# A change to a kernel

A Trainium2 kernel in Tile for eight cores. Each change is traced through the code before it is run; then its result is given, and at the end why.

## The inputs

From the reference program:

~~~python
D_MODEL = 1024
BATCH = 1
SEQ = 1024
DEPTH = 2
N_MIXERS = 2
N_LRU_LAYERS = (DEPTH + 1) // 2
N_SB_LAYERS = DEPTH // 2
LRU_HEADS = max(4, D_MODEL // 64)
LRU_BLOCK = max(16, (((4 * D_MODEL) // 3) // LRU_HEADS) // 16 * 16)
LRU_WIDTH = LRU_HEADS * LRU_BLOCK
LRU_C = 8.0
CONV_WIDTH = 4
SB_HEAD_DIM = 64
SB_HEADS = max(4, D_MODEL // SB_HEAD_DIM)
SB_WIDTH = SB_HEADS * SB_HEAD_DIM
Q_BLOCK = 128
RMS_EPS = 1e-6
kernel_name = "hybrid_rglru_stickbreaking_trunk"
_drawn_inputs = setup_float32
def setup_float32(seed: int = 0) -> dict:
    key = jax.random.key(0)
    ks = jax.random.split(key, 12)
    f32 = jnp.float32
    x = jax.random.normal(ks[0], (BATCH, SEQ, D_MODEL), f32)
    norm_g = 1.0 + 0.02 * jax.random.normal(ks[1], (DEPTH, D_MODEL), f32)
    final_norm_g = 1.0 + 0.02 * jax.random.normal(ks[2], (D_MODEL,), f32)
    lru_w_in = jax.random.normal(ks[3], (N_LRU_LAYERS, D_MODEL, 2 * LRU_WIDTH), f32) * D_MODEL ** -0.5
    lru_conv_w = jax.random.normal(ks[4], (N_LRU_LAYERS, CONV_WIDTH, LRU_WIDTH), f32) * CONV_WIDTH ** -0.5
    lru_conv_b = 0.01 * jax.random.normal(ks[5], (N_LRU_LAYERS, LRU_WIDTH), f32)
    lru_w_gates = jax.random.normal(ks[6], (N_LRU_LAYERS, LRU_HEADS, LRU_BLOCK, 2 * LRU_BLOCK), f32) * LRU_BLOCK ** -0.5
    lru_b_gates = 0.01 * jax.random.normal(ks[7], (N_LRU_LAYERS, LRU_HEADS, 2 * LRU_BLOCK), f32)
    u = jax.random.uniform(ks[8], (N_LRU_LAYERS, LRU_WIDTH), f32, minval=0.9, maxval=0.999)
    a0 = u ** (1.0 / LRU_C)
    lru_lambda = jnp.log(a0) - jnp.log1p(-a0)
    lru_w_out = jax.random.normal(ks[9], (N_LRU_LAYERS, LRU_WIDTH, D_MODEL), f32) * LRU_WIDTH ** -0.5
    sb_w_in = jax.random.normal(ks[10], (N_SB_LAYERS, D_MODEL, 4 * SB_WIDTH), f32) * D_MODEL ** -0.5
    sb_w_out = jax.random.normal(ks[11], (N_SB_LAYERS, SB_WIDTH, D_MODEL), f32) * SB_WIDTH ** -0.5
    return {"x": x, "norm_g": norm_g, "final_norm_g": final_norm_g,
            "lru_w_in": lru_w_in, "lru_conv_w": lru_conv_w, "lru_conv_b": lru_conv_b,
            "lru_w_gates": lru_w_gates, "lru_b_gates": lru_b_gates, "lru_lambda": lru_lambda,
            "lru_w_out": lru_w_out, "sb_w_in": sb_w_in, "sb_w_out": sb_w_out}
def setup_float32(seed=0):
    import zlib
    import numpy as np
    out = dict(_drawn_inputs(seed))
    spreads = {}
    factors = {'norm_g': 3.594, 'final_norm_g': 2.784, 'lru_b_gates': 8.0}
    for name, (base, spread) in spreads.items():
        noise = np.random.default_rng([zlib.crc32(name.encode()), seed]).standard_normal(out[name].shape)
        drawn = base * np.exp(spread * noise) if base else spread * noise
        out[name] = __import__('jax').numpy.asarray(drawn.astype(out[name].dtype))
    for name, factor in factors.items():
        out[name] = (out[name] * factor).astype(out[name].dtype)
    return out
def setup_inputs():
    return {k: jnp.asarray(v).astype(jnp.bfloat16) for k, v in setup_float32(0).items()}
~~~

## The kernel

This version passes the check below.

~~~python
from concourse import mybir
import concourse.bass as bass
from concourse.libnrt import (
    TRN2_NUM_CORES_PER_NODE,
    PhysicalAddress,
    get_dma_mask_from_physical,
    logical_to_physical_core_id,
)
BF = mybir.dt.bfloat16
F32 = mybir.dt.float32
AF = mybir.ActivationFunctionType
OP = mybir.AluOpType
GROUPS = [list(range(8))]
ALL = ("core_a", "core_b", "hbm")
EPS = 1e-6
BIG = 30000.0
def input_shard_spec():
    return {
        "lru_conv_w": (None, None, ALL),
        "lru_conv_b": (None, ALL),
        "lru_w_gates": (None, ALL, None, None),
        "lru_b_gates": (None, ALL, None),
        "lru_lambda": (None, ALL),
    }
def kernel(tc, ins, outs):
    nc = tc.nc
    V, S, G, T, SY = nc.vector, nc.scalar, nc.gpsimd, nc.tensor, nc.sync
    out = outs[0][0]
    x = ins["x"][0]
    from contextlib import ExitStack
    es = ExitStack()
    with es:
        wp = es.enter_context(tc.sbuf_pool(name="wp", bufs=1))
        wo1 = wp.tile([128, 10, 1024], BF, name="wo1")
        wo2 = wp.tile([128, 8, 1024], BF, name="wo2")
        sbw = wp.tile([128, 8, 512], BF, name="sbw")
        sbr = sbw
        h2T = [[wp.tile([128, 8, 2, 128], BF, name=f"h2T{f}{i}") for i in range(2)] for f in range(2)]
        rB = [wp.tile([128, 8, 65], F32, name=f"rB{f}") for f in range(2)]
        rbo = [wp.tile([128, 65], F32, name=f"rbo{f}") for f in range(2)]
        vr = [wp.tile([128, 4], F32, name=f"vr{f}") for f in range(2)]
        x2b = [[wp.tile([128, 256], BF, name=f"x2b{f}{i}") for i in range(2)] for f in range(2)]
        h2o = [[wp.tile([128, 2, 128], BF, name=f"h2o{f}{i}") for i in range(2)] for f in range(2)]
        xown = wp.tile([128, 2, 512], BF, name="xown")
        x2 = [wp.tile([128, 512], F32, name=f"x2{f}") for f in range(2)]
        fg = wp.tile([128, 512], BF, name="fg")
        sel2 = wp.tile([128, 128], F32, name="sel2")
        yg = [wp.tile([80, 8, 2, 64], BF, name=f"yg{f}") for f in range(2)]
        og = [wp.tile([128, 8, 64], BF, name=f"og{c}") for c in range(2)]
        ob = [wp.tile([128, 512], BF, name=f"ob{c}") for c in range(2)]
        sq2 = wp.tile([128, 512], BF, name="sq2")
        ident = wp.tile([128, 128], BF, name="ident")
        identf = wp.tile([128, 128], F32, name="identf")
        negtri = wp.tile([128, 128], BF, name="negtri")
        selw = wp.tile([128, 255], BF, name="selw")
        ygr = [wp.tile([128, 5, 2, 64], BF, name=f"ygr{f}") for f in range(2)]
        ogr = [wp.tile([128, 8, 64], BF, name=f"ogr{c}") for c in range(2)]
        kA = wp.tile([128, 2, 1024], BF, name="kA")
        qA = wp.tile([128, 2, 1024], BF, name="qA")
        mhalf = wp.tile([128, 8], F32, name="mhalf")
        stat2 = wp.tile([128, 8], F32, name="stat2")
        prm = wp.tile([128, 28], F32, name="prm")
        prmb = wp.tile([128, 28], BF, name="prmb")
        lru = ExitStack()
        lp = lru.enter_context(tc.sbuf_pool(name="lp", bufs=1))
        psm = lru.enter_context(tc.psum_pool(name="psm", bufs=5))
        pst = lru.enter_context(tc.psum_pool(name="pst", bufs=3))
        xs = [lp.tile([128, 1024], BF, name=f"x{i}") for i in range(8)]
        xT = [lp.tile([128, 8, 512], BF, name=f"xT{i}") for i in range(2)]
        wir = [lp.tile([128, 8, 160], BF, name=f"wir{i}") for i in range(2)]
        wx = lp.tile([128, 8, 2, 128], BF, name="wx")
        wc = lp.tile([128, 8, 128], BF, name="wc")
        rstdB = [lp.tile([128, 512], F32, name=f"rstdB{i}") for i in range(2)]
        xbs = [lp.tile([80, 1040], BF, name=f"xbs{i}") for i in range(2)]
        xc = [lp.tile([96, 1024], BF, name=f"xc{i}") for i in range(2)]
        wg = lp.tile([96, 2, 160], BF, name="wg")
        praw = [lp.tile([n, 128], BF, name=f"praw{i}") for i, n in enumerate((8, 2, 10, 8))]
        L = lp.tile([80, 2], F32, name="L")
        m4L = lp.tile([80, 2], F32, name="m4L")
        p2L = lp.tile([80, 2], F32, name="p2L")
        diag = lp.tile([80, 8, 80], BF, name="diag")
        ssq = [lp.tile([128, 4], F32, name=f"ssq{i}") for i in range(2)]
        rs = [lp.tile([128, 4], F32, name=f"rs{i}") for i in range(2)]
        thg = [lp.tile([80, 512], BF, name=f"thg{h}") for h in range(2)]
        junk = lp.tile([128, 512], BF, name="junk")
        sqj = lp.tile([128, 1024], BF, name="sqj")
        def quad(name, dt):
            return [[lp.tile([80, 512], dt, name=f"{name}{h}{f}") for f in range(2)] for h in range(2)]
        thr, thi, av = quad("thr", F32), quad("thi", BF), quad("av", F32)
        Wv = thr
        sg, p1, qq = quad("sg", BF), quad("p1", BF), quad("qq", BF)
        gs = [[lp.tile([96, 512], BF, name=f"gs{h}{f}") for f in range(2)] for h in range(2)]
        hh, sW = quad("hh", BF), quad("sW", BF)
        def warm(n):
            pw = psm.tile([128, 512], F32, name="pw", tag="m")
            for _ in range(n):
                T.matmul(pw[:], lhsT=junk[:, 0:128], rhs=junk[:], start=True, stop=True)
        ms = ExitStack()
        ms.enter_context(tc.manual_schedule())
        V.memset(ident[:], 1.0)
        V.memset(praw[1][:], 0.0)
        V.memset(praw[2][:], 0.0)
        V.memset(junk[:], 0.0)
        S.dma_start(out=praw[1][0:2, 0:80], in_=ins["lru_lambda"][0].rearrange("(h p) -> h p", p=80))
        S.activation(L[:], junk[0:80, 0:2], AF.Softplus)
        for i in range(4):
            SY.dma_start(out=xs[i][:], in_=x[128 * i:128 * i + 128, :])
        SY.dma_start(out=praw[0][:], in_=ins["norm_g"][0].rearrange("(k p) -> k p", p=128))
        SY.dma_start(out=praw[2][0:8, 0:80], in_=ins["lru_conv_w"][0].rearrange("k (h p) -> (k h) p", p=80))
        SY.dma_start(out=praw[2][8:10, 0:80], in_=ins["lru_conv_b"][0].rearrange("(h p) -> h p", p=80))
        pid = G.partition_id()
        G.affine_select(out=ident[:], in_=ident[:], pattern=[[1, 128]], base=0, channel_multiplier=-1,
                        compare_op=OP.is_equal, fill=0.0)
        def load_wi(p):
            G.dma_start(out=wir[p][:, :, 0:160], in_=ins["lru_w_in"][0][:, bass.ds(pid * 160 + 1280 * p, 160)].rearrange("(k p) c -> p k c", p=128))
        load_wi(0)
        load_wi(1)
        G.memset(mhalf[:], -0.5)
        G.memset(xc[0][64:96], 1.0)
        G.memset(xc[1][64:96], 1.0)
        V.memset(wx[:, :, :, 80:96], 0.0)
        def selects():
            G.memset(negtri[:], -1.0)
            G.affine_select(out=negtri[:], in_=negtri[:], pattern=[[-1, 128]], base=0, channel_multiplier=1,
                            compare_op=OP.is_gt, fill=0.0)
            for h in range(2):
                rows = slice(64 - 64 * h, 96 - 64 * h)
                G.memset(kA[rows, h], -1.0)
                G.affine_select(out=kA[rows, h].rearrange("p (j s) -> p j s", s=128),
                                in_=kA[rows, h].rearrange("p (j s) -> p j s", s=128),
                                pattern=[[-1, 8], [0, 128]], base=0, channel_multiplier=1,
                                compare_op=OP.is_gt, fill=0.0)
        def load_sbw(w):
            G.dma_start(out=sbr[:, :, 128 * w:128 * w + 128],
                        in_=ins["sb_w_in"][0][:, bass.ds(pid * 128 + 1024 * w, 128)].rearrange("(k p) c -> p k c", p=128))
        V.tensor_copy(identf[:], ident[:])
        V.tensor_copy(sel2[:], ident[:])
        V.tensor_copy(sel2[0:64, 64:128], ident[0:64, 0:64])
        V.tensor_copy(sel2[64:128, 0:64], ident[64:128, 64:128])
        V.memset(xbs[0][:, 0:3], 0.0)
        V.memset(xbs[1][:, 0:3], 0.0)
        warm(5)
        def rsqrt(dst, src, n):
            V.tensor_scalar(out=src, in0=src, scalar1=1.0 / 1024.0, scalar2=EPS, op0=OP.mult, op1=OP.add)
            G.tensor_tensor(out=dst, in0=src, in1=mhalf[:, 0:n], op=OP.pow)
        def SQ(i):
            S.activation(sqj[:], xs[i][:], AF.Square, accum_out=ssq[i // 4][:, i % 4:i % 4 + 1])
        def TR(i):
            pt = pst.tile([128, 8, 128], BF, name="pt")
            for k in range(8):
                T.transpose(pt[:, k], xs[i][:, 128 * k:128 * k + 128], ident[:])
            V.tensor_copy(xT[i // 4][:, :, 128 * (i % 4):128 * (i % 4) + 128], pt[:])
        def BC(hf):
            pb = psm.tile([128, 512], F32, name="pb", tag="m")
            for i in range(4):
                T.matmul(pb[:, 128 * i:128 * i + 128], lhsT=rs[hf][:, i:i + 1].to_broadcast([128, 128]),
                         rhs=identf[:], start=True, stop=True)
            V.tensor_copy(rstdB[hf][:], pb[:])
        lhs = {(0, 0): lambda k: wx[:, k, 0, 0:80], (0, 1): lambda k: wx[:, k, 0, 0:112], (1, 0): lambda k: wx[:, k, 1],
               (1, 1): lambda k: wx[:, k, 1, 0:112], (2, 0): lambda k: wc[:, k], (2, 1): lambda k: wc[:, k]}
        rows = {(0, 0): 80, (0, 1): 112, (1, 0): 128, (1, 1): 112, (2, 0): 128, (2, 1): 128}
        def inproj(w, hf, bc=None, ps=None, ks=range(8)):
            if ps is None:
                ps = psm.tile([128, 512], F32, name="ps", tag="m")
            for k in ks:
                T.matmul(ps[0:rows[w, hf]], lhsT=lhs[w, hf](k), rhs=xT[hf][:, k], start=(k == 0), stop=(k == 7))
                if bc is not None and k == 5:
                    BC(bc)
            return ps
        def XBE(ps, h, f):
            V.tensor_tensor(out=xbs[h][:, 3 + 512 * f:3 + 512 * f + 512], in0=ps[0:80], in1=rstdB[f][0:80], op=OP.mult)
        def GX(ps, f, h):
            V.tensor_tensor(out=gs[h][f][64:80], in0=ps[96:112], in1=rstdB[f][96:112], op=OP.mult)
        pcs = {}
        def CONV(h, f, bias=True):
            pc = psm.tile([80, 512], F32, name="pc", tag="m")
            for k in range(4):
                T.matmul(pc[:], lhsT=diag[:, 2 * k + h], rhs=xbs[h][:, 512 * f + k:512 * f + k + 512], start=(k == 0), stop=(k == 3))
            pcs[h, f] = pc
            if bias:
                BIAS(h, f)
        def BIAS(h, f):
            pc = pcs[h, f]
            V.tensor_scalar(out=xc[h][0:80, 512 * f:512 * f + 512], in0=pc[:], scalar1=prm[0:80, 18 + h:19 + h], scalar2=None, op0=OP.add)
        def GATES(h, f):
            t = slice(512 * f, 512 * f + 512)
            pr = psm.tile([80, 512], F32, name="pr", tag="m")
            T.matmul(pr[:], lhsT=wg[0:81, h, 0:80], rhs=xc[h][0:81, t], start=True, stop=True)
            pi = psm.tile([80, 512], F32, name="pi", tag="m")
            T.matmul(pi[:], lhsT=wg[0:81, h, 80:160], rhs=xc[h][0:81, t], start=True, stop=True)
            S.activation(thr[h][f][:], pr[:], AF.Tanh, scale=0.5)
            S.activation(thi[h][f][:], pi[:], AF.Tanh, scale=0.5)
            S.activation(av[h][f][:], thr[h][f][:], AF.Exp, scale=m4L[:, h:h + 1], bias=m4L[:, h:h + 1])
            S.activation(Wv[h][f][:], thr[h][f][:], AF.Tanh, scale=p2L[:, h:h + 1], bias=p2L[:, h:h + 1])
        def P1(h, f):
            t = slice(512 * f, 512 * f + 512)
            G.tensor_scalar(out=thi[h][f][:], in0=thi[h][f][:], scalar1=1.0, scalar2=1.0, op0=OP.mult, op1=OP.add)
            G.tensor_tensor(out=p1[h][f][:], in0=thi[h][f][:], in1=xc[h][0:80, t], op=OP.mult)
        def SQRT(h, f):
            S.activation(sW[h][f][:], Wv[h][f][:], AF.Sqrt, scale=0.25)
        def QQ(h, f):
            V.scalar_tensor_tensor(out=qq[h][f][:], in0=av[h][f][:], scalar=1.0, in1=p1[h][f][:], op0=OP.add, op1=OP.mult)
        def SCAN(h, f):
            V.tensor_tensor(out=qq[h][f][:], in0=sW[h][f][:], in1=qq[h][f][:], op=OP.mult)
            V.tensor_tensor_scan(out=hh[h][f][:], data0=av[h][f][:], data1=qq[h][f][:],
                                 initial=(0.0 if f == 0 else hh[h][0][:, 511:512]), op0=OP.mult, op1=OP.add)
        def GE(pg, h, f):
            r = slice(64 * h, 64 * h + 64)
            V.tensor_tensor(out=gs[h][f][0:64], in0=pg[r], in1=rstdB[f][r], op=OP.mult)
        def TG(h, f):
            if f == 0:
                S.activation(thg[h][:], gs[h][f][0:80], AF.Tanh, scale=0.5)
                G.tensor_scalar(out=thg[h][:], in0=thg[h][:], scalar1=0.5, scalar2=0.5, op0=OP.mult, op1=OP.add)
                G.tensor_tensor(out=sg[h][f][:], in0=thg[h][:], in1=gs[h][f][0:80], op=OP.mult)
            else:
                S.activation(sg[h][f][:], gs[h][f][0:80], AF.Silu)
        def YG(h, f):
            V.tensor_tensor(out=yg[f][:, :, h], in0=hh[h][f][:].rearrange("p (s t) -> p s t", t=64),
                            in1=sg[h][f][:].rearrange("p (s t) -> p s t", t=64), op=OP.mult)
        def foldsb(k):
            V.tensor_scalar(out=sbw[:, k], in0=sbr[:, k], scalar1=prm[:, 20 + k:21 + k], scalar2=None, op0=OP.mult)
        def fold(ks):
            for k in ks:
                V.tensor_scalar(out=wx[:, k, :, 0:80], in0=wir[0][:, k].rearrange("p (h c) -> p h c", h=2), scalar1=prm[:, k:k + 1],
                                scalar2=None, op0=OP.mult)
        def foldg():
            w4 = wir[1][:].rearrange("p k (h c) -> p k h c", h=2)
            for h in range(2):
                V.tensor_tensor(out=wx[:, :, 1 - h, 96:112], in0=w4[:, :, h, 64:80],
                                in1=prmb[:, 0:8].unsqueeze(2).to_broadcast([128, 8, 16]), op=OP.mult)
            V.tensor_copy(wx[:, :, 1, 112:128], wx[:, :, 0, 96:112])
        def foldc():
            w4 = wir[1][:].rearrange("p k (h c) -> p k h c", h=2)
            for k in range(8):
                G.tensor_scalar(out=wc[:, k].rearrange("p (h c) -> p h c", h=2), in0=w4[:, k, :, 0:64], scalar1=prm[:, k:k + 1],
                                scalar2=1.0, op0=OP.mult, op1=OP.mult)
        def small(i, n, lo):
            pp = psm.tile([128, n], BF, name="pp", tag="m")
            T.transpose(pp[:], praw[i][:], ident[0:n, 0:n])
            V.tensor_copy(prm[:, lo:lo + n], pp[:])
            V.tensor_copy(prmb[:, lo:lo + n], pp[:])
        for i in range(4):
            SQ(i)
            if i == 0:
                for m in range(4, 8):
                    SY.dma_start(out=xs[m][:], in_=x[128 * m:128 * m + 128, :])
                SY.dma_start(out=praw[3][:], in_=ins["norm_g"][1].rearrange("(k p) -> k p", p=128))
                SY.dma_start(out=wg[0:80], in_=ins["lru_w_gates"][0].rearrange("h i o -> i h o"))
                SY.dma_start(out=wg[80:81], in_=ins["lru_b_gates"][0].unsqueeze(0))
                for R in range(8):
                    SY.dma_start(out=wo1[16 * R:16 * R + 16],
                                 in_=ins["lru_w_out"][0][R * 160:R * 160 + 160].rearrange("(b a) d -> a b d", a=16))
            TR(i)
            if i == 0:
                small(1, 2, 8)
                S.activation(L[:], prm[0:80, 8:10], AF.Softplus, scale=-1.0)
        small(0, 8, 0)
        warm(1)
        fold(range(5))
        rsqrt(rs[0][:], ssq[0][:], 4)
        fold(range(5, 8))
        for i in range(4, 8):
            SQ(i)
        xh = x.rearrange("(f s) c -> s f c", f=2)
        for n in range(2):
            G.dma_start(out=xown[64 * n:64 * n + 64], in_=xh[bass.ds(pid * 64, 64), :, 512 * n:512 * n + 512])
        for n in range(2):
            SY.dma_start(out=fg[64 * n:64 * n + 64], in_=ins["final_norm_g"][512 * n:512 * n + 512].unsqueeze(0).to_broadcast([64, 512]))
        V.tensor_scalar(out=m4L[:], in0=L[:], scalar1=-4.0, scalar2=None, op0=OP.mult)
        V.tensor_scalar(out=p2L[:], in0=L[:], scalar1=2.0, scalar2=None, op0=OP.mult)
        x00 = inproj(0, 0)
        foldc()
        small(2, 10, 10)
        foldg()
        V.tensor_tensor(out=diag[:], in0=ident[0:80, 0:80].unsqueeze(1).to_broadcast([80, 8, 80]),
                        in1=prmb[0:80, 10:18].unsqueeze(2).to_broadcast([80, 8, 80]), op=OP.mult)
        BC(0)
        XBE(x00, 0, 0)
        x10 = inproj(1, 0)
        CONV(0, 0, False)
        XBE(x10, 1, 0)
        BIAS(0, 0)
        CONV(1, 0)
        load_sbw(0)
        load_sbw(1)
        rsqrt(rs[1][:], ssq[1][:], 4)
        GATES(0, 0)
        P1(0, 0)
        load_sbw(3)
        V.tensor_tensor(out=gs[0][0][64:96], in0=x10[96:128], in1=rstdB[0][96:128], op=OP.mult)
        TR(4)
        GATES(1, 0)
        P1(1, 0)
        gd = psm.tile([128, 512], F32, name="gd", tag="m")
        T.matmul(gd[0:16], lhsT=ident[64:96, 80:96], rhs=gs[0][0][64:96], start=True, stop=True)
        g0 = inproj(2, 0)
        V.tensor_copy(gs[1][0][64:80], gd[0:16])
        TR(5)
        BC(1)
        GE(g0, 0, 0)
        GE(g0, 1, 0)
        TR(6)
        TG(0, 0)
        TG(1, 0)
        TR(7)
        small(3, 8, 20)
        load_sbw(2)
        QQ(0, 0)
        SQRT(0, 0)
        SQRT(1, 0)
        x01 = inproj(0, 1)
        QQ(1, 0)
        SCAN(0, 0)
        YG(0, 0)
        SCAN(1, 0)
        YG(1, 0)
        XBE(x01, 0, 1)
        x11 = inproj(1, 1)
        GX(x01, 1, 1)
        XBE(x11, 1, 1)
        CONV(0, 1)
        GX(x11, 1, 0)
        g1 = inproj(2, 1)
        GATES(0, 1)
        with tc.collective(replica_groups=GROUPS, sems=8,
                           shared_outs=[t[:] for t in (*ygr, *h2T[0], *h2T[1], *rB)]) as cc:
            sA, sH, sR = cc.sems[0:2], cc.sems[2:6], cc.sems[6:8]
            def a2a1(f):
                n = cc.remote_dma_broadcast_einops(ygr[f][:], yg[f][:], remote_sem=sA[f],
                                                   rearrange="R (b a) S h t -> S (R a) b h t", sizes={"a": 16})
                cc.wait_inc(sA[f], n, acquire=[ygr[f][:]])
            def omm(f, i, po):
                for j in range(10):
                    for n in range(2):
                        T.matmul(po[64 * n:64 * n + 64], lhsT=ygr[f][:, j % 5, j // 5],
                                 rhs=wo1[:, j, 512 * n + 256 * i:512 * n + 256 * i + 256], start=(j == 0), stop=(j == 9))
                V.tensor_tensor(out=x2b[f][i][:], in0=po[:], in1=xown[:, f, 256 * i:256 * i + 256], op=OP.add)
            na = {}
            def otr(f, i, pt, eng=S):
                for k in range(2):
                    T.transpose(pt[:, k], x2b[f][i][:, 128 * k:128 * k + 128], ident[:])
                (S.copy if eng is S else V.tensor_copy)(h2o[f][i][:], pt[:])
                na[f, i] = cc.remote_dma_broadcast_einops(h2T[f][i][:], h2o[f][i][:], remote_sem=sH[2 * f + i],
                                                          repeat="R p k t -> S p R k t")
            def ostat(f, po):
                for i in range(2):
                    t = slice(256 * i, 256 * i + 256)
                    V.tensor_tensor(out=x2[f][:, t], in0=po[i][:], in1=xown[:, f, t], op=OP.add)
            def osq(f):
                S.activation(sq2[:], x2[f][:], AF.Square, accum_out=stat2[:, f:f + 1])
            def orstd(f, p1_):
                T.matmul(p1_, lhsT=sel2[:], rhs=stat2[:, f:f + 1], start=True, stop=True)
                V.tensor_scalar(out=stat2[:, f:f + 1], in0=p1_, scalar1=1.0 / 1024.0, scalar2=EPS, op0=OP.mult, op1=OP.add)
                G.tensor_tensor(out=rbo[f][:, 64:65], in0=stat2[:, f:f + 1], in1=mhalf[:, 0:1], op=OP.pow)
            def orB(f, p2_):
                T.matmul(p2_, lhsT=rbo[f][0:64, 64:65].to_broadcast([64, 128]), rhs=identf[0:64, 0:64], start=True, stop=True)
                V.tensor_copy(rbo[f][:, 0:64], p2_)
                n = cc.remote_dma_broadcast_einops(rB[f][:], rbo[f][:], remote_sem=sR[f], repeat="R p t -> S p R t")
                cc.wait_inc(sR[f], n, acquire=[rB[f][:]])
            def hwait(f, i):
                cc.wait_inc(sH[2 * f + i], na[f, i], acquire=[h2T[f][i][:]])
            a2a1(0)
            selects()
            P1(0, 1)
            for k in (0, 1, 4, 5):
                foldsb(k)
            po0 = [psm.tile([128, 256], F32, name="po", tag="m") for _ in range(2)]
            omm(0, 0, po0[0])
            omm(0, 1, po0[1])
            otr(0, 0, pst.tile([128, 2, 128], BF, name="pt2", tag="pt"), V)
            otr(0, 1, pst.tile([128, 2, 128], BF, name="pt2", tag="pt"), V)
            ostat(0, po0)
            osq(0)
            CONV(1, 1)
            pb = psm.tile([128, 512], F32, name="pb0", tag="m")
            orstd(0, pb[:, 0:1])
            GATES(1, 1)
            pb = psm.tile([128, 512], F32, name="pb0", tag="m")
            orB(0, pb[:, 0:64])
            GE(g1, 0, 1)
            GE(g1, 1, 1)
            for k in (2, 3, 6, 7):
                foldsb(k)
            P1(1, 1)
            QQ(0, 1)
            SQRT(0, 1)
            SQRT(1, 1)
            QQ(1, 1)
            TG(0, 1)
            TG(1, 1)
            SCAN(0, 1)
            SCAN(1, 1)
            YG(0, 1)
            YG(1, 1)
            a2a1(1)
            lru.close()
            ap = es.enter_context(tc.sbuf_pool(name="ap", bufs=1))
            ar = es.enter_context(tc.sbuf_pool(name="ar", bufs=6))
            ph = ExitStack()
            pa = es.enter_context(tc.psum_pool(name="pa", bufs=2))
            pz = es.enter_context(tc.psum_pool(name="pz", bufs=2))
            pm = ph.enter_context(tc.psum_pool(name="pm", bufs=2))
            qP = ap.tile([128, 1024], BF, name="qP")
            kP = ap.tile([128, 1024], BF, name="kP")
            vT = ap.tile([128, 8, 128], BF, name="vT")
            sgt = ap.tile([128, 1024], BF, name="sgt")
            gt = ap.tile([128, 1024], BF, name="gt")
            tg = ap.tile([128, 1024], BF, name="tg")
            x3 = [ap.tile([128, 512], F32, name=f"x3{c}") for c in range(2)]
            sr = ap.tile([128, 4], F32, name="sr")
            epst = ap.tile([128, 1], F32, name="epst")
            oall = ap.tile([128, 2, 7, 512], BF, name="oall")
            V.memset(epst[:], EPS)
            def proj(w, c, i, ps):
                for k in range(2):
                    for n in range(2):
                        T.matmul(ps[:], lhsT=sbw[:, 4 * n + 2 * i + k, 128 * w:128 * w + 128], rhs=h2T[c][i][:, :, k, 64 * n:64 * n + 64],
                                 start=(i == 0 and k == 0 and n == 0), stop=(i == 1 and k == 1 and n == 1))
                return ps
            def rBc(c):
                return rB[c][:, :, 0:64]
            def c4(ap_):
                return ap_.rearrange("p (r t) -> p r t", t=64)
            def evq(ps, c):
                V.scalar_tensor_tensor(out=c4(qP[:, 512 * c:512 * c + 512]), in0=c4(ps[:]), scalar=0.125, in1=rBc(c), op0=OP.mult, op1=OP.mult)
            def evk(ps, c):
                V.tensor_tensor(out=c4(kP[:, 512 * c:512 * c + 512]), in0=c4(ps[:]), in1=rBc(c), op=OP.mult)
            def evg(ps, c):
                V.tensor_tensor(out=c4(gt[:, 512 * c:512 * c + 512]), in0=c4(ps[:]), in1=rBc(c), op=OP.mult)
            def pad(c):
                for h in range(2):
                    r = slice(64 * h, 64 * h + 64)
                    t = slice(512 * c, 512 * c + 512)
                    V.tensor_copy(qA[r, h, t], qP[r, t])
                    V.tensor_copy(kA[r, h, t], kP[r, t])
            blist = [(c, j) for c in range(2) for j in range(4 * c + 4)]
            blocks = {}
            def geom(c, j):
                lo = max(128 * j, 512 * c)
                return lo, 512 * (c + 1) - lo
            def phase1(c, j):
                lo, w = geom(c, j)
                z = pz.tile([128, 2, 512], F32, name="z", tag="z")
                for h in range(2):
                    r = slice(64 * h, 64 * h + 64)
                    T.matmul(z[:, h, 0:w], lhsT=kP[r, 128 * j:128 * j + 128], rhs=qP[r, lo:lo + w], start=True, stop=True)
                spf = ap.tile([128, 2, w], F32, name=f"spf{c}_{j}")
                sp = ap.tile([128, 2, w], BF, name=f"sp{c}_{j}")
                S.activation(spf[:], z[:, :, 0:w], AF.Softplus)
                if 128 * j >= 512 * c:
                    G.affine_select(out=sp[:, :, 0:128], in_=spf[:, :, 0:128], pattern=[[0, 2], [1, 128]], base=0,
                                    channel_multiplier=-1, compare_op=OP.is_gt, fill=0.0)
                    G.affine_select(out=spf[:, :, 0:128], in_=spf[:, :, 0:128], pattern=[[0, 2], [1, 128]], base=0,
                                    channel_multiplier=-1, compare_op=OP.is_gt, fill=BIG)
                    if w > 128:
                        V.tensor_copy(sp[:, :, 128:w], spf[:, :, 128:w])
                else:
                    G.tensor_copy(sp[:], spf[:])
                blocks[c, j] = (spf, sp)
            pR = {}
            def rsum(c):
                pR = pa.tile([128, 512], F32, name="pR", tag="av")
                m = 2 * c + 2
                for j in range(m):
                    for g in range(2):
                        for h in range(2):
                            o = 64 - 64 * h + 32 * g
                            i = j + m * g
                            lo, w = geom(c, i)
                            T.matmul(pR[o:o + 32, 512 - w:512], lhsT=selw[:, 127 - i:159 - i], rhs=blocks[c, i][1][:, h],
                                     start=(j == 0), stop=(j == m - 1))
                for h in range(2):
                    o = 64 - 64 * h
                    if c == 0:
                        V.tensor_copy(qA[o:o + 32, h, 0:256], pR[o:o + 32, 0:256])
                        V.tensor_copy(qA[o:o + 64, h, 256:512], pR[o:o + 64, 256:512])
                    else:
                        V.tensor_copy(qA[o:o + 64, h, 512:1024], pR[o:o + 64])
            pv = {}
            def vproj(j):
                c = j // 4
                if j % 4 == 0:
                    pv[c] = pa.tile([128, 4, 128], F32, name="pv", tag="av")
                m = 0
                for i in range(2):
                    for k in range(2):
                        for n in range(2):
                            for o in range(2):
                                T.matmul(pv[c][64 * o:64 * o + 64, j % 4], lhsT=h2T[c][i][:, 2 * (j % 4) + o, k, 64 * n:64 * n + 64],
                                         rhs=sbw[:, 4 * n + 2 * i + k, 256:384], start=(m == 0), stop=(m == 7))
                            m += 1
                if j % 4 == 3:
                    V.tensor_copy(vr[c][0:64], rB[c][0:64, 0::2, 64])
                    V.tensor_copy(vr[c][64:128], rB[c][64:128, 1::2, 64])
                    V.tensor_tensor(out=vT[:, 4 * c:4 * c + 4], in0=pv[c][:], in1=vr[c][:].unsqueeze(2).to_broadcast([128, 4, 128]), op=OP.mult)
            hwait(0, 0)
            hwait(0, 1)
            q0 = pm.tile([128, 512], F32, name="pq", tag="mm")
            k0 = pm.tile([128, 512], F32, name="pq", tag="mm")
            g0 = pa.tile([128, 512], F32, name="pg", tag="av")
            for i in range(2):
                for w, ps in ((0, q0), (1, k0), (3, g0)):
                    proj(w, 0, i, ps)
            evq(q0, 0)
            evk(k0, 0)
            evg(g0, 0)
            V.memset(qA[:], 0.0)
            V.memset(selw[:], 0.0)
            V.memset(selw[:, 127:128], 1.0)
            for h in range(2):
                o = 64 - 64 * h
                V.tensor_copy(kA[o + 32:o + 64, h], kA[o:o + 32, h])
            for j in range(4):
                vproj(j)
            phase1(0, 0)
            phase1(0, 1)
            po1 = [pm.tile([128, 512], F32, name="po1", tag="mm")[:, 0:256] for i in range(2)]
            omm(1, 0, po1[0])
            omm(1, 1, po1[1])
            zt = pa.tile([128, 2, 512], BF, name="pt1", tag="av")
            for i in range(2):
                otr(1, i, zt[:, i, 0:256].rearrange("p (k t) -> p k t", k=2), V)
            ostat(1, po1)
            osq(1)
            pad(0)
            phase1(0, 2)
            phase1(0, 3)
            pb = pa.tile([128, 512], F32, name="pb1", tag="av")
            orstd(1, pb[:, 0:1])
            rsum(0)
            orB(1, pb[:, 64:128])
            hwait(1, 0)
            hwait(1, 1)
            G.dma_start(out=wo2[:], in_=ins["sb_w_out"][0].rearrange("(k p) d -> p k d", p=128))
            V.memset(oall[:], 0.0)
        with tc.collective(replica_groups=GROUPS, sems=5, shared_outs=[t[:] for t in (*ogr, oall)]) as cc:
            sO, sF = cc.sems[0:2], cc.sems[2:5]
            q1 = pm.tile([128, 512], F32, name="pq", tag="mm")
            k1 = pm.tile([128, 512], F32, name="pq", tag="mm")
            for i in range(2):
                for w, ps in ((0, q1), (1, k1)):
                    proj(w, 1, i, ps)
            evq(q1, 1)
            evk(k1, 1)
            vproj(4)
            phase1(1, 0)
            phase1(1, 1)
            vproj(5)
            vproj(6)
            phase1(1, 2)
            phase1(1, 3)
            vproj(7)
            pad(1)
            phase1(1, 4)
            phase1(1, 5)
            g1 = pa.tile([128, 512], F32, name="pg", tag="av")
            for i in range(2):
                proj(3, 1, i, g1)
            evg(g1, 1)
            phase1(1, 6)
            phase1(1, 7)
            pav, zs = {}, []
            def scores(c, j):
                lo, w = geom(c, j)
                spf, sp = blocks[c, j]
                z = (pz, pz, pz3)[len(zs) % 3].tile([128, 2, 512], F32, name="z2", tag="z")
                zs.append(z)
                for h in range(2):
                    T.matmul(z[:, h, 0:w], lhsT=kA[:, h, 128 * j:128 * j + 128], rhs=qA[:, h, lo:lo + w], start=True, stop=False)
                    T.matmul(z[:, h, 0:w], lhsT=negtri[:], rhs=sp[:, h], start=False, stop=True)
                V.tensor_tensor(out=spf[:], in0=z[:, :, 0:w], in1=spf[:], op=OP.subtract)
                att = ar.tile([128, 2, 512], BF, name="att")
                S.activation(att[:, :, 0:w], spf[:], AF.Exp)
                blocks[c, j] = att
            def av_(c, j):
                lo, w = geom(c, j)
                if c not in pav:
                    pav[c] = pa.tile([128, 512], F32, name="pav", tag="av")
                for h in range(2):
                    T.matmul(pav[c][64 * h:64 * h + 64, 512 - w:512], lhsT=vT[:, j, 64 * h:64 * h + 64], rhs=blocks[c, j][:, h, 0:w],
                             start=(j == 0), stop=(j == 4 * c + 3))
            def ogout(c):
                t = slice(512 * c, 512 * c + 512)
                V.tensor_tensor(out=og[c][:].rearrange("p s t -> p (s t)"), in0=pav[c][:], in1=sgt[:, t], op=OP.mult)
                n = cc.remote_dma_broadcast_einops(ogr[c][:], og[c][:], remote_sem=sO[c], rearrange="R p S t -> S p R t")
                cc.wait_inc(sO[c], n, acquire=[ogr[c][:]])
            def gate(c):
                t = slice(512 * c, 512 * c + 512)
                S.activation(tg[:, t], gt[:, t], AF.Tanh, scale=0.5)
                G.tensor_scalar(out=tg[:, t], in0=tg[:, t], scalar1=0.5, scalar2=0.5, op0=OP.mult, op1=OP.add)
                G.tensor_tensor(out=sgt[:, t], in0=tg[:, t], in1=gt[:, t], op=OP.mult)
            ph.close()
            pz3 = es.enter_context(tc.psum_pool(name="pz3", bufs=1))
            order = [(0, j) for j in range(4)] + [(1, j) for j in range(8)]
            def S_(*idx):
                for i in idx:
                    scores(*order[i])
            def A_(*idx):
                for i in idx:
                    av_(*order[i])
            gate(0)
            S_(0, 1)
            rsum(1)
            S_(2)
            gate(1)
            S_(3)
            A_(0)
            S_(4, 5)
            A_(1, 2)
            S_(6, 7)
            A_(3, 4)
            ogout(0)
            S_(8, 9)
            A_(5, 6)
            S_(10, 11)
            A_(7, 8, 9, 10, 11)
            ogout(1)
            def o2mm(c, po, lo, w):
                for R in range(8):
                    for n in range(2):
                        T.matmul(po[64 * n:64 * n + 64], lhsT=ogr[c][:, R], rhs=wo2[:, R, 512 * n + lo:512 * n + lo + w],
                                 start=(R == 0), stop=(R == 7))
                t = slice(lo, lo + w)
                V.tensor_tensor(out=x3[c][:, t], in0=po, in1=x2[c][:, t], op=OP.add)
            def arms(m, sends, waited):
                for arm in tc.SwitchCoreId([mybir.EngineType.Pool], n=TRN2_NUM_CORES_PER_NODE):
                    rank = arm.logical % 8
                    first = arm.logical - rank
                    phys = [logical_to_physical_core_id(first + r, arm.node_id_4, trn_type="TRN2") for r in range(8)]
                    masks = [get_dma_mask_from_physical(p, phys[0]) for p in phys]
                    if rank == 0:
                        if m == 0:
                            cc.wait_entry_barrier(synchronizes=[oall[:]])
                        c, lo, w = waited
                        cc.wait_inc(sF[m], sum(bin(k).count("1") for k in masks[1:]), acquire=[oall[:, c, :, lo:lo + w]])
                    else:
                        pa_ = PhysicalAddress.from_phys(phys[0], node_id=arm.node_id_4)
                        for sem, c, lo, w in sends:
                            cc.remote_dma(oall[:, c, rank - 1, lo:lo + w], ob[c][:, lo:lo + w], remote_sem=sF[sem],
                                          pid=pa_.pnc, routing_id=pa_.rid, dma_engine_mask=masks[rank])
            def store(c, lo, w):
                for n in range(2):
                    d = slice(512 * n + lo, 512 * n + lo + w)
                    SY.dma_start(out=out[512 * c + 64:512 * c + 512, d].rearrange("(r t) d -> t r d", t=64),
                                 in_=oall[64 * n:64 * n + 64, c, :, lo:lo + w])
            def own(c):
                for n in range(2):
                    SY.dma_start(out=out[512 * c:512 * c + 64, 512 * n:512 * n + 512], in_=ob[c][64 * n:64 * n + 64])
            po = pa.tile([128, 512], F32, name="po2", tag="av")
            o2mm(0, po[:], 0, 512)
            S.activation(sr[:, 2:3], epst[:], AF.Sqrt)
            S.activation(sq2[:], x3[0][:], AF.Square, accum_out=stat2[:, 4:5])
            pb = pz3.tile([128, 2, 512], F32, name="pb3", tag="z")
            T.matmul(pb[:, 0, 0:1], lhsT=sel2[:], rhs=stat2[:, 4:5], start=True, stop=True)
            S.activation(sr[:, 0:1], pb[:, 0, 0:1], AF.Sqrt, bias=epst[:], scale=1.0 / 1024.0)
            V.reciprocal(sr[:, 1:2], sr[:, 0:1])
            V.scalar_tensor_tensor(out=ob[0][:], in0=x3[0][:], scalar=sr[:, 1:2], in1=fg[:], op0=OP.mult, op1=OP.mult)
            for i in range(2):
                t = slice(256 * i, 256 * i + 256)
                po = pz.tile([128, 2, 512], F32, name="po3", tag="z")
                o2mm(1, po[:, 0, 0:256], 256 * i, 256)
                S.activation(sq2[:, t], x3[1][:, t], AF.Square, accum_out=stat2[:, 5 + i:6 + i])
            V.tensor_tensor(out=x3[1][:, 0:256], in0=x3[1][:, 0:256], in1=fg[:, 0:256], op=OP.mult)
            for i in range(2):
                T.matmul(pb[:, 1, 0:1], lhsT=sel2[:], rhs=stat2[:, 5 + i:6 + i], start=(i == 0), stop=(i == 1))
            S.activation(sr[:, 2:3], pb[:, 1, 0:1], AF.Sqrt, bias=epst[:], scale=1.0 / 1024.0)
            V.reciprocal(sr[:, 3:4], sr[:, 2:3])
            V.tensor_scalar(out=ob[1][:, 0:256], in0=x3[1][:, 0:256], scalar1=sr[:, 3:4], scalar2=None, op0=OP.mult)
            V.scalar_tensor_tensor(out=ob[1][:, 256:512], in0=x3[1][:, 256:512], scalar=sr[:, 3:4], in1=fg[:, 256:512], op0=OP.mult, op1=OP.mult)
            arms(0, [(0, 0, 0, 512)], (0, 0, 512))
            arms(1, [(1, 1, 0, 256), (2, 1, 256, 256)], (1, 0, 256))
            arms(2, [], (1, 256, 256))
        own(0)
        store(0, 0, 512)
        own(1)
        store(1, 0, 256)
        store(1, 256, 256)
        ms.close()
~~~

## The check

Each version is built for the chip and then run in the instruction-level simulator with its race detector on. The run must end, and the outputs must be finite and agree with the reference within bounds. A version can fail by a data race, a semaphore race, a deadlock, NaN or inf, wrong values, a read of memory that it has not written, or a refusal by the build. The simulator fills memory that was never written with NaN and refuses most reads of bytes that still belong to an earlier tile. Tile gives a tile its slot at its first write; tiles of one tag take their slots in the order in which the code first writes them, while other ready work may be reordered; a deadlock over slots is found when the kernel is built.

## Change 1, to the kernel above

~~~diff
--- before.py
+++ after.py
@@ -409,7 +409,7 @@
             x3 = [ap.tile([128, 512], F32, name=f"x3{c}") for c in range(2)]
             sr = ap.tile([128, 4], F32, name="sr")
             epst = ap.tile([128, 1], F32, name="epst")
-            oall = ap.tile([128, 2, 7, 512], BF, name="oall")
+            oall = wo1[:].rearrange("p j d -> p (j d)")[:, 0:7168].rearrange("p (c r d) -> p c r d", c=2, r=7)
             V.memset(epst[:], EPS)
             def proj(w, c, i, ps):
                 for k in range(2):
@@ -452,11 +452,14 @@
                                     channel_multiplier=-1, compare_op=OP.is_gt, fill=0.0)
                     G.affine_select(out=spf[:, :, 0:128], in_=spf[:, :, 0:128], pattern=[[0, 2], [1, 128]], base=0,
                                     channel_multiplier=-1, compare_op=OP.is_gt, fill=BIG)
-                    if w > 128:
-                        V.tensor_copy(sp[:, :, 128:w], spf[:, :, 128:w])
                 else:
                     G.tensor_copy(sp[:], spf[:])
                 blocks[c, j] = (spf, sp)
+            def sp1(c, j):
+                lo, w = geom(c, j)
+                spf, sp = blocks[c, j]
+                if 128 * j >= 512 * c and w > 128:
+                    V.tensor_copy(sp[:, :, 128:w], spf[:, :, 128:w])
             pR = {}
             def rsum(c):
                 pR = pa.tile([128, 512], F32, name="pR", tag="av")
@@ -489,10 +492,10 @@
                                 T.matmul(pv[c][64 * o:64 * o + 64, j % 4], lhsT=h2T[c][i][:, 2 * (j % 4) + o, k, 64 * n:64 * n + 64],
                                          rhs=sbw[:, 4 * n + 2 * i + k, 256:384], start=(m == 0), stop=(m == 7))
                             m += 1
-                if j % 4 == 3:
-                    V.tensor_copy(vr[c][0:64], rB[c][0:64, 0::2, 64])
-                    V.tensor_copy(vr[c][64:128], rB[c][64:128, 1::2, 64])
-                    V.tensor_tensor(out=vT[:, 4 * c:4 * c + 4], in0=pv[c][:], in1=vr[c][:].unsqueeze(2).to_broadcast([128, 4, 128]), op=OP.mult)
+            def vev(c):
+                V.tensor_copy(vr[c][0:64], rB[c][0:64, 0::2, 64])
+                V.tensor_copy(vr[c][64:128], rB[c][64:128, 1::2, 64])
+                V.tensor_tensor(out=vT[:, 4 * c:4 * c + 4], in0=pv[c][:], in1=vr[c][:].unsqueeze(2).to_broadcast([128, 4, 128]), op=OP.mult)
             hwait(0, 0)
             hwait(0, 1)
             q0 = pm.tile([128, 512], F32, name="pq", tag="mm")
@@ -505,11 +508,6 @@
             evk(k0, 0)
             evg(g0, 0)
             V.memset(qA[:], 0.0)
-            V.memset(selw[:], 0.0)
-            V.memset(selw[:, 127:128], 1.0)
-            for h in range(2):
-                o = 64 - 64 * h
-                V.tensor_copy(kA[o + 32:o + 64, h], kA[o:o + 32, h])
             for j in range(4):
                 vproj(j)
             phase1(0, 0)
@@ -517,48 +515,56 @@
             po1 = [pm.tile([128, 512], F32, name="po1", tag="mm")[:, 0:256] for i in range(2)]
             omm(1, 0, po1[0])
             omm(1, 1, po1[1])
+            vev(0)
             zt = pa.tile([128, 2, 512], BF, name="pt1", tag="av")
             for i in range(2):
                 otr(1, i, zt[:, i, 0:256].rearrange("p (k t) -> p k t", k=2), V)
             ostat(1, po1)
             osq(1)
-            pad(0)
+            sp1(0, 0)
+            sp1(0, 1)
             phase1(0, 2)
             phase1(0, 3)
+            pad(0)
+            V.memset(selw[:], 0.0)
+            V.memset(selw[:, 127:128], 1.0)
             pb = pa.tile([128, 512], F32, name="pb1", tag="av")
             orstd(1, pb[:, 0:1])
-            rsum(0)
-            orB(1, pb[:, 64:128])
+            sp1(0, 2)
             hwait(1, 0)
             hwait(1, 1)
-            G.dma_start(out=wo2[:], in_=ins["sb_w_out"][0].rearrange("(k p) d -> p k d", p=128))
-            V.memset(oall[:], 0.0)
-        with tc.collective(replica_groups=GROUPS, sems=5, shared_outs=[t[:] for t in (*ogr, oall)]) as cc:
-            sO, sF = cc.sems[0:2], cc.sems[2:5]
             q1 = pm.tile([128, 512], F32, name="pq", tag="mm")
             k1 = pm.tile([128, 512], F32, name="pq", tag="mm")
-            for i in range(2):
-                for w, ps in ((0, q1), (1, k1)):
-                    proj(w, 1, i, ps)
+            proj(0, 1, 0, q1)
+            proj(1, 1, 0, k1)
+            orB(1, pb[:, 64:128])
+            sp1(0, 3)
+            for h in range(2):
+                o = 64 - 64 * h
+                V.tensor_copy(kA[o + 32:o + 64, h], kA[o:o + 32, h])
+            G.dma_start(out=wo2[:], in_=ins["sb_w_out"][0].rearrange("(k p) d -> p k d", p=128))
+        with tc.collective(replica_groups=GROUPS, sems=5, shared_outs=[*(t[:] for t in ogr), oall]) as cc:
+            sO, sF = cc.sems[0:2], cc.sems[2:5]
+            proj(0, 1, 1, q1)
+            proj(1, 1, 1, k1)
             evq(q1, 1)
             evk(k1, 1)
-            vproj(4)
+            for j in range(4, 8):
+                vproj(j)
+            rsum(0)
             phase1(1, 0)
             phase1(1, 1)
-            vproj(5)
-            vproj(6)
-            phase1(1, 2)
-            phase1(1, 3)
-            vproj(7)
-            pad(1)
-            phase1(1, 4)
-            phase1(1, 5)
+            vev(1)
             g1 = pa.tile([128, 512], F32, name="pg", tag="av")
             for i in range(2):
                 proj(3, 1, i, g1)
+                for j in range(2 * i + 2, 2 * i + 4):
+                    phase1(1, j)
             evg(g1, 1)
-            phase1(1, 6)
-            phase1(1, 7)
+            pad(1)
+            for j in range(4, 8):
+                phase1(1, j)
+                sp1(1, j)
             pav, zs = {}, []
             def scores(c, j):
                 lo, w = geom(c, j)
@@ -630,7 +636,7 @@
                     masks = [get_dma_mask_from_physical(p, phys[0]) for p in phys]
                     if rank == 0:
                         if m == 0:
-                            cc.wait_entry_barrier(synchronizes=[oall[:]])
+                            cc.wait_entry_barrier(synchronizes=[oall])
                         c, lo, w = waited
                         cc.wait_inc(sF[m], sum(bin(k).count("1") for k in masks[1:]), acquire=[oall[:, c, :, lo:lo + w]])
                     else:
@@ -671,8 +677,8 @@
             arms(1, [(1, 1, 0, 256), (2, 1, 256, 256)], (1, 0, 256))
             arms(2, [], (1, 256, 256))
         own(0)
+        own(1)
         store(0, 0, 512)
-        own(1)
         store(1, 0, 256)
         store(1, 256, 256)
         ms.close()
~~~

### Trace

1. The diff in order.
- `oall` stops being an `ap` tile and becomes a view of `wo1`: `[:, 0:7168]` split c=2, r=7, d=512.
- `phase1` loses its V copy of `sp[:, :, 128:w]`; the new `sp1(c, j)` holds it.
- `vproj` loses its evacuation; `vev(c)` holds it (`vr`, `rB`, `pv`, `vT`).
- The `selw` memsets and the `kA` copy move later. `vev(0)`, `sp1`, `pad(0)`, `rsum(0)`, `orB(1)` and `hwait(1, i)` are reordered. `q1` and `k1` (tag `mm`) get their i=0 half in the first collective.
- `V.memset(oall[:], 0.0)` goes; `shared_outs` takes `oall` itself.
- `vproj(4..7)`, `rsum(0)`, `phase1(1, j)`, `vev(1)`, `g1`, `pad(1)` and `sp1(1, j)` are regrouped.
- The barrier names `oall`; `own(1)` precedes the stores.

2. Is the view legal and in bounds? `wo1` is `[128, 10, 1024]`, 10240 elements per partition; 2·7·512 = 7168 fits. Dim 0 remains the partition, so the Trainium skill's rule that partitions come from dim 0 alone holds. `oall[:, c, rank - 1, lo:lo + w]` is at most c=1, rank 7: offset 3584 + 3072 + 512 = 7168, the end. `oall` is now an access pattern, and the list `[*(t[:] for t in ogr), oall]` and `synchronizes=[oall]` pass it as one. SBUF use falls by 14336 bytes per partition.

3. With the memset gone, who writes those bytes before `store` reads them? Every core runs `SY.dma_start(out=wo1[16 * R:16 * R + 16], ...)` for R = 0..7: 128 partitions, with b=10 rows of 1024 each. Everything is written. Rank 0's seven slots are then overwritten by ranks 1..7 for c=0 in one piece and c=1 in two pieces of 256. Other ranks store weights where they stored zeros; neither is the full answer, and the assembled result is rank 0's. The weights are finite.

4. Can a peer overwrite `wo1` on rank 0 while `omm(1, i)` still reads it? The last readers are the `omm(1, 0)` and `omm(1, 1)` matmuls. Their sums go through V to `x2b[1][i]`, then `otr(1, i)` transposes, copies into `h2o` and sends. Each peer has `hwait(1, 0)` and `hwait(1, 1)` ahead of its `proj` calls for c=1, whose results feed `ob[1]`. The c=0 sends come later still: arms(0) follows the whole attention, and even `ob[0]` waits for `ogr[0]` data that rank 0 broadcast late in its program. On rank 0 the PE matmul stream of `omm` precedes all of that through completed V reads. The entry barrier over `oall` comes on top. This closes at `cc.wait_inc(sH[2 * f + i], na[f, i], ...)`.

5. Does every consumer of `sp` get columns 128:w? For c=0 widths are 512, 384, 256, 128. `sp1(0, 0)`, `sp1(0, 1)`, `sp1(0, 2)` copy; `sp1(0, 3)` has w=128 and does nothing. All precede `rsum(0)`. For c=1, j=0..3 are below the diagonal, so `G.tensor_copy(sp[:], spf[:])` fills them; j=4..7 get `sp1(1, j)` directly after the last `phase1(1, j)`. The G selects touch columns 0:128 only, disjoint from the copy.

6. How often does `phase1(1, j)` run? The `g1` loop gives `range(2, 4)` at i=0 and `range(4, 6)` at i=1. Then `for j in range(4, 8)` runs 4 and 5 again. Suspicion: do the second `spf1_4` and `sp1_4` tiles, in a pool of `bufs=1`, wait for ever? The first `spf1_4` is written by S and read by two G selects, all earlier in program order; the first `sp1_4` is written by one G select and never read. `blocks[1, 4]` is replaced, so no later instruction holds the old tiles. The slot is freed once those G selects finish, and nothing they wait for lies behind the second Softplus. Values are recomputed from the same `kP` and `qP`. It costs time only, and `sp1(1, 4)` fills the new `sp`.

7. Tag `av`, two slots, by first write: `g0` slot 0, `pv[0]` slot 1, `zt` slot 0 after `evg(g0, 0)`, `pb1` slot 1 after `vev(0)`, `pv[1]` slot 0 after the `otr` copies, `pR` of `rsum(0)` slot 1 after `orB(1)`'s V copy, `g1` slot 1 after `rsum(0)`'s V copies, `pR` of `rsum(1)` slot 0 after `vev(1)`, `pav[0]` slot 1 after `evg(g1, 1)`, `pav[1]` slot 0, `po2` slot 1 after `ogout(0)`. Each release stands on V before the V instruction that needs the new tile, and PE needs nothing behind itself: `vev(0)` precedes `orstd(1)`, and `rsum(0)`'s V copies precede the `g1` projections. No cycle.

8. Tag `mm`: `q0`, `k0`, two `po1`, then `q1`, `k1`. `po1` is freed by `ostat(1, po1)`, long before `proj(0, 1, 0, q1)`. The groups in `q1` and `k1` stay open across `orB(1)`'s matmul, which writes `pb`, a different bank; `g1`'s group stays open across `phase1`, which writes `z` banks. The Trainium skill says `first_mm` clears only its own bank's bits, so no open group is harmed. The second halves use i=1 with start false and stop at k=1, n=1. Good.

9. Could the new order of remote waits deadlock the cores? `hwait(1, i)` now precedes `orB(1)`'s send. It waits for the `otr(1, i)` sends, which every core makes earlier, needing only `ygr[1]`. `orB(1)` needs `rbo[1][:, 64:65]`, whose G pow is in `orstd(1)`, before `hwait`. Its send follows, and the `rB[1]` wait follows that. `evq(q1, 1)` and `vev(1)` read `rB[1]` after the acquire. No core withholds a send that another needs first.

10. Moved small writes. `selw` is memset before `rsum(0)`. `kA[o + 32:o + 64, h]` copies rows that `selects()` set, and `pad` writes the other 64 rows for that h; the first full read of `kA` is `scores`, later. `qA` is zeroed before `pad(0)` and before `rsum(0)` fills its o rows; `scores(0, 0)` follows both. `vT` is written by both `vev` calls before `A_(0)`. `vr` copies have one input each, so the Vector two-input quadrant warning is not touched.

11. `own(1)` earlier on SY: it reads `ob[1]` and writes `out[512:576]`, while `store(0, ...)` writes 64:512 and `store(1, ...)` writes 576:1024. These are disjoint, and `ob[1]` needs no wait that depends on the stores.

12. Weighing. The duplicated `phase1(1, 4)` and `phase1(1, 5)` are redundant but legal. The riskiest new access is the remote write into bytes of `wo1` still needed by `omm(1, i)`; the h2T exchange at `hwait(1, i)`, with the entry barrier on `oall`, closes it. Remaining doubt lies in how the collective treats a view that covers part of a tile. The forecast is a pass.

Verdict before the run: it passes the check (chance of passing: 87 in 100).

### Result

The version passed the check.

## Why change 1 passed

A near version read memory that it had not written, or went out of bounds:

~~~text
concourse.bass_interp.WorkerFailure: Worker process crashed during simulation: 1 (exit code 1), 2 (exit code 1), 3 (exit code 1), 4 (exit code 1), 5 (exit code 1), 6 (exit code 1), 7 (exit code 1), 8 (exit code 1)
Worker 1 raised RuntimeError: Attempt to read data for sbuf tensor sp1_4_1095 (id: 157) accessed memory that's potentially conflicting with
- sp1_4_1069 (line 448, id: 153)
(The other workers' errors are in this exception's `raised`, and on stderr.)
~~~

From that version to this one:

~~~diff
--- before.py
+++ after.py
@@ -562,10 +562,8 @@
                     phase1(1, j)
             evg(g1, 1)
-            sp1(1, 4)
             pad(1)
             for j in range(4, 8):
                 phase1(1, j)
-                if 4 < j:
-                    sp1(1, j)
+                sp1(1, j)
             pav, zs = {}, []
             def scores(c, j):
~~~

The place most open to a break is the `sp` tile of block (1, 4), made twice. The `g1` loop calls `phase1(1, 4)` at i=1, and `for j in range(4, 8)` calls it again, so `blocks[1, 4]` then names a second `sp1_4` tile in a pool of `bufs=1`. The change moved the copy of columns 128:w out of `phase1`; for (1, 4), w is 512, and the Pool select writes only columns 0:128. Columns 128:512 of the second tile are therefore written only by `sp1(1, j)` if it runs after the second `phase1(1, 4)`. In this version it does, for every j from 4 to 7.

The near version called `sp1(1, 4)` before the loop and guarded the loop's call with `if 4 < j`. Its copy went into the first tile. The second tile then kept bytes belonging to the first, and the message says so: `sp1_4_1095` conflicts with `sp1_4_1069`. The reader is likely the `rsum(1)` matmul on `blocks[c, i][1][:, h]`.

The rule is the check's refusal, given in the text above, of a read of bytes that still belong to an earlier tile. The first `sp1_4` is unread here, so replacing it loses nothing.

On a chip. No chip run of this version is shown, and a pass in the simulator leaves that open.

The trace in hindsight. The forecast was right. Steps 5 and 6 decided it: `sp1(1, j)` comes after the last `phase1(1, j)`, and the first `sp1_4` is never read.

One step is false. Step 9 says of `hwait(1, i)`, "It waits for the `otr(1, i)` sends"; `cc.wait_inc` by default only declares a count and executes nothing. On the TensorE queue the first reader of the acquired buffer waits: for `hwait(1, 0)` it is `proj(0, 1, 0, q1)`, ahead of the matmul in `orB(1)`; for `hwait(1, 1)` it is `proj(0, 1, 1, q1)`, after that matmul. The conclusion still stands.

Step 3's "the assembled result is rank 0's" rested on a part not printed; the pass supports it. The pass also settles, for the simulator, the doubt about a collective taking a view that covers part of a tile.

To carry over. When part of a tile's initialisation is split out of a function that is called twice for one tile name, check that the split-off write follows the last call and goes to the tile that later reads use.
